# Two-layer network of attention, state-space scans, expert retrieval, mixers and feed-forward stages

A Trainium2 kernel in Tile, and a series of changes to it. Each change is traced through the code, then its result is given.

The kernel carries 256 tokens of width 1024 through two layers, with weights streamed from HBM in units of up to 1024 columns. Most fp32 matmul weights and activations are split by ScalarE and VectorE (GpSimd takes some) into a high and a low float32r part, and `mm3` and `down` sum three TensorE products of those parts in PSUM. PSUM holds four `acc` banks mainly for residual sums, two `mm` banks and two `tr` banks; `norm_T` normalises, scales and transposes a residual (or the context) into the next matmul operand. Generators such as `ada`, `topk`, `gates` and `v_blocks` are interleaved in code order, so that modulation vectors and expert weights are produced beside the matmuls. Tracked reads and writes, the slot counts of each tag and the release of a tile after its last access order the engines.

## The inputs

The reference program's inputs, by name, type and shape:

~~~text
x: float32 [1, 256, 1024]
norm1_g: float32 [1, 1024]
w_in: float32 [1, 1024, 11296]
q_norm_g: float32 [1, 64]
k_norm_g: float32 [1, 64]
conv_w: float32 [1, 4, 4096]
conv_b: float32 [1, 4096]
dt_bias: float32 [1, 32]
a_log: float32 [1, 32]
d_skip: float32 [1, 32]
ssd_norm_g: float32 [1, 2048]
w_attn_o: float32 [1, 1024, 1024]
w_ssd_o: float32 [1, 2048, 1024]
w_out: float32 [1, 1024, 1024]
norm2_g: float32 [1, 1024]
w_peer_q: float32 [1, 1024, 2048]
peer_keys1: float32 [1, 8, 128, 128]
peer_keys2: float32 [1, 8, 128, 128]
peer_u: float32 [1, 16384, 1024]
peer_v: float32 [1, 16384, 1024]
c_2: float32 [1, 1024]
ctx_2: float32 [1, 256, 1024]
c_ctx_2: float32 [1024]
ada_w_2: float32 [2, 1024, 6144]
ada_b_2: float32 [2, 6144]
norm_mix_w_2: float32 [2, 1024]
norm_ffn_w_2: float32 [2, 1024]
ev_w_in_2: float32 [1, 1024, 4096]
ev_w_out_2: float32 [1, 1024, 1024]
na_rpb_2: float32 [1, 8, 15, 31]
hg_lb_logits_2: float32 [2, 2, 512]
hg_norm_w_2: float32 [1, 512]
od_w_in_2: float32 [1, 1024, 3072]
od_conv_w_2: float32 [1, 3, 1024]
od_conv_b_2: float32 [1, 1024]
od_w_out_2: float32 [1, 1024, 1024]
ffn_w_up_2: float32 [2, 1024, 5632]
ffn_conv_w_2: float32 [2, 3, 2816]
ffn_conv_b_2: float32 [2, 2816]
ffn_w_down_2: float32 [2, 2816, 1024]
final_norm_w_2: float32 [1024]
~~~

## The kernel

This version passes the check below. Parts that the changes do not touch are left out, as marked.

~~~python
import itertools
from contextlib import ExitStack
import numpy as np
import concourse.bass as bass
from concourse import mybir
F32 = mybir.dt.float32
F32R = mybir.dt.float32r
BF = mybir.dt.bfloat16
I32 = mybir.dt.int32
U32 = mybir.dt.uint32
AF = mybir.ActivationFunctionType
OP = mybir.AluOpType
AX = mybir.AxisListType
D = 1024
T = 256
EPS = 1e-6
NEG = -1e30
FF = 2816
def constants():
    i = np.arange(128)
    t = np.arange(T)
    dist = np.concatenate([i[:, None] - t[None, :128], 128 + i[:, None] - t[None, :]], 1).astype(np.float32)
# ... lines 23 to 34 left out
    win = np.tile(win, (2, 1))
    rowmask = (i[:, None] // 32 == np.arange(4)[None, :]).astype(np.float32)
    sel = np.tile(np.eye(32, dtype=np.float32), (3, 1))
# ... lines 38 to 44 left out
def lay_out(name, a):
    return np.ascontiguousarray(a[..., ::-1] if name == "na_rpb_2" else a)
def program(tc, I, out, C, taps=None, upto=99):
    nc = tc.nc
    taps = taps or {}
    V, S, G, P, Q = nc.vector, nc.scalar, nc.gpsimd, nc.tensor, nc.sync
    def tap(name, ap):
        if name in taps:
            Q.dma_start(taps[name], ap)
    top = ExitStack()
    cst = top.enter_context(tc.tile_pool(name="cst", bufs=1, reuse_waits="tile"))
    psp = top.enter_context(tc.tile_pool(name="psp", bufs=2, space=bass.MemoryType.PSUM))
    stream = top.enter_context(tc.tile_pool(name="stream", bufs=3, reuse_waits="tile"))
    keep = top.enter_context(tc.tile_pool(name="keep", bufs=1, reuse_waits="tile"))
    class _W:
        pool = None
        def tile(self, *a, **k):
            return self.pool.tile(*a, **k)
    wrk = _W()
    mm_tags = [("mm",), 0]
    def ps_mm(shape=(128, 256)):
        mm_tags[1] += 1
        tag = mm_tags[0][mm_tags[1] % len(mm_tags[0])]
        return psp.tile(list(shape), F32, name=tag, bufs=4 if tag == "acc" else 2)
    def ps_tr(shape):
        return psp.tile(list(shape), F32, name="tr", bufs=2)
    def ps_acc(shape=(128, 512)):
        return psp.tile(list(shape), F32, name="acc", bufs=4)
    x0 = I["x"].rearrange("b (n p) d -> p (b n) d", p=128)
    ident = cst.tile([128, 128], F32, name="ident")
# ... lines 75 to 93 left out
    cols = cst.tile([128, pos], F32, name="cols")
    def load_stage(i, eng):
        st = wrk.tile([128, 128], F32, name="t256", bufs=3)
# ... lines 97 to 105 left out
    def put_stage(i, st, n):
        pt = ps_tr((128, 128))
        P.transpose(pt[:, :n], st[:n, :], ident[:n, :n])
        V.tensor_copy(cols[:, starts[i]:starts[i] + n], pt[:, :n])
    def col(name, i=0, n=1):
        key, idx = name.rstrip("0123456789"), name[len(name.rstrip("0123456789")):]
        stride = {"cw": (32,), "ab": (48, 8), "nm": (8,), "nf": (8,), "fw": (66, 22), "fb": (22,), "ow": (8,),
                  "lb": (8,)}.get(key, ())
        if name in colpos:
            key, idx = name, ""
        p = colpos[key] + sum(int(d) * w for d, w in zip(idx, stride)) + i
        return cols[:, p:p + n]
    ones = cst.tile([128, 8], F32, name="ones")
    V.memset(ones, 1.0)
    csil = cst.tile([128, 2, 8], F32, name="csil")
    def prepare_cols():
        for w, nm_ in enumerate(("c", "cc")):
            S.activation(csil[:, w], col(nm_, 0, 8), AF.Tanh, scale=0.5)
            V.scalar_tensor_tensor(csil[:, w], csil[:, w], 1.0, col(nm_, 0, 8), op0=OP.add, op1=OP.mult)
            V.tensor_scalar(csil[:, w], csil[:, w], 0.5, None, op0=OP.mult)
        V.tensor_scalar(col("cw", 0, 128), col("cw", 0, 128), 0.5, None, op0=OP.mult)
        V.tensor_scalar(col("cb", 0, 32), col("cb", 0, 32), 0.5, None, op0=OP.mult)
    rowed = {slot: nc.dram_tensor(f"row_{slot}", (8, 128), F32, kind="Internal").ap()
             for slot in (0, 2, 3, 5, 6, 8, 9, 11, 12, "s0", "s1", "s2", "s3", "s4")}
    msc = cst.tile([128, 5, 8], F32, name="msc")
    mods = cst.tile([128, 14, 8], F32, name="mods")
    def ada(l, chunks, width, raws, accs, prods):
        rawc, prodc, accc = itertools.cycle(raws), itertools.cycle(prods), itertools.cycle(accs)
        for j, dests in chunks:
            acc_ = [next(accc) for _ in dests]
            for k in range(8):
                for o in range(0, D, width):
                    raw = next(rawc)
                    Q.dma_start(raw, I["ada_w_2"][l, k * 128:(k + 1) * 128, j * D + o:j * D + o + width])
                    for (slot, w), a in zip(dests, acc_):
                        a = a[:, o:o + width]
                        if k == 0:
                            S.activation(a, raw, AF.Copy, scale=csil[:, w, k:k + 1])
                        else:
                            t = next(prodc)
                            S.activation(t, raw, AF.Copy, scale=csil[:, w, k:k + 1])
                            G.tensor_tensor(a, a, t, op=OP.add)
                    yield
            yield
            for (slot, w), a in zip(dests, acc_):
                for q in range(2):
                    pt = ps_tr((128, 4, 128))
                    for c in range(4):
                        P.transpose(pt[:, c], a[:, (4 * q + c) * 128:(4 * q + c) * 128 + 128], ident)
                    V.tensor_reduce(mods[:, slot, 4 * q:4 * q + 4], pt, axis=AX.X, op=OP.add)
                V.tensor_tensor(mods[:, slot], mods[:, slot], col(f"ab{l}{j}", 0, 8), op=OP.add)
            yield
            for slot, w in dests:
                to_row(slot, mods[:, slot])
    def to_row(slot, src):
        if slot in rowed:
            pt = ps_tr((8, 128))
            P.transpose(pt, src, ident)
            row8 = cst.tile([8, 128], F32, name="row8", bufs=2)
            V.tensor_copy(row8, pt)
            Q.dma_start(rowed[slot], row8)
    def row(dst, slot):
        Q.dma_start(dst, bass.AP(tensor=rowed[slot].tensor, offset=0, ap=[[0, 128], [1, D]]))
    def bcast_row(ap, n):
        return bass.AP(tensor=ap.tensor, offset=ap.offset, ap=[[0, 128], [1, n]])
    pool_every = [0, 0]
    after = []
    def held():
        st = ExitStack()
        for ins in after:
            st.enter_context(tc.issue_after(ins.ins))
        return st
    def split(raw, hi, lo, weights=False):
        S.activation(hi, raw, AF.Copy)
        eng = V
        if weights and pool_every[0]:
            pool_every[1] += 1
            eng = V if pool_every[1] % pool_every[0] else G
        eng.tensor_tensor(lo, raw, hi.bitcast(F32), op=OP.subtract)
    def mm3(ps, a, b, start, stop):
        ah, al = a
        bh, bl = b
        P.matmul(ps, ah, bh, start=start, stop=False)
        P.matmul(ps, ah, bl, start=False, stop=False)
        P.matmul(ps, al, bh, start=False, stop=stop)
    turns = {}
    def widen(pool=None, raw=0, parts=0):
        for kind, n in (("wraw", raw), ("whi", parts), ("wlo", parts)):
            turns[kind] = itertools.cycle([(pool, kind + "x", n)] * n + [(stream, kind, 3)] * 3)
    widen()
    def buf(kind):
        pool, name, n = next(turns[kind])
        return pool.tile([128, 1024], F32 if kind == "wraw" else F32R, name=name, bufs=n)
    def unit(dram):
        raw = buf("wraw")
        if len(dram.shape) == 3:
            raw = raw[:, :dram.shape[1] * dram.shape[2]].rearrange("p (k c) -> p k c", k=dram.shape[1])
        Q.dma_start(raw, dram)
        return raw
    def hilo():
        return buf("whi"), buf("wlo")
    def load_up(W, c0, n=256):
        units = []
        for u in range(2):
            raw = unit(W[u * 512:u * 512 + 512, c0:c0 + n].rearrange("(k p) c -> p k c", p=128))
            hi, lo = (t[:, :4 * n].rearrange("p (k c) -> p k c", k=4) for t in hilo())
            with held():
                split(raw, hi, lo, True)
            units.append((hi, lo))
        return units
    def load_dn(W, k0, gate=None, n=2, bufs=()):
        units = []
        for u in range(n):
            raw = unit(W[(k0 + u) * 128:(k0 + u + 1) * 128])
            hi, lo = bufs[u] if u < len(bufs) else hilo()
            with held():
                if gate is not None:
                    G.tensor_tensor(raw, raw, gate, op=OP.mult)
                split(raw, hi, lo, gate is None)
            units.append((hi, lo))
        return units
    def up_T(units, cg, h, ps, k0=0, nk=8, start=True, stop=True):
        for k in range(nk):
            hi, lo = units[k // 4]
            cs = slice(cg * 128, cg * 128 + 128)
            mm3(ps, (hi[:, k % 4, cs], lo[:, k % 4, cs]), (h[0][:, k0 + k], h[1][:, k0 + k]),
                start and k == 0, stop and k == nk - 1)
    def up_N(units, tt, h, ps):
        for k in range(8):
            hi, lo = units[k // 4]
            ts = slice(tt * 128, tt * 128 + 128)
            mm3(ps, (h[0][:, k, ts], h[1][:, k, ts]), (hi[:, k % 4], lo[:, k % 4]), k == 0, k == 7)
    def down(units, hk, acc, start, stop, free=False, tts=(0, 1)):
        n = len(units)
        steps = [(tt, u, (0, 1)) for u in range(n) for tt in tts]
        if stop:
            steps = [(0, u, (0, 1)) for u in range(n)] + [(1, u, (hf,)) for hf in range(2) for u in range(n)]
        def emit():
            for tt, u, halves in steps:
                hi, lo = units[u]
                ts = slice(tt * 128, tt * 128 + 128)
                ah, al = hk[u][0][:, ts], hk[u][1][:, ts]
                st_, sp_ = start and u == 0, stop and u == n - 1
                for hf in halves:
                    fs = slice(hf * 512, hf * 512 + 512)
                    P.matmul(acc[tt][hf], ah, hi[:, fs], start=st_, stop=False, skip_group_check=free)
                    P.matmul(acc[tt][hf], ah, lo[:, fs], start=False, stop=False, skip_group_check=free)
                for hf in halves:
                    fs = slice(hf * 512, hf * 512 + 512)
                    P.matmul(acc[tt][hf], al, hi[:, fs], start=False, stop=sp_ and not free, skip_group_check=free)
        if stop:
            with tc.manual_schedule(engines={mybir.EngineType.PE}):
                emit()
        else:
            emit()
    def start_acc(acc, x, stop=False):
        for tt in range(2):
            for hf in range(2):
                P.matmul(acc[tt][hf], ident, x[:, tt, hf * 512:hf * 512 + 512], start=True, stop=stop)
    def new_acc():
        return [[ps_acc() for _ in range(2)] for _ in range(2)]
    def rsqrt(v, mul, add):
        n = v.shape[-1]
        V.tensor_scalar(v, v, mul, add, op0=OP.mult, op1=OP.add)
        t = wrk.tile([128, 2, n], F32, name=f"rq{n}")
        y = wrk.tile([128, n], F32, name=f"ry{n}")
# ... lines 272 to 276 left out
            V.scalar_tensor_tensor(v if it == 2 else y, t[:, 1], 1.5, y, op0=OP.add, op1=OP.mult)
    def warm(src):
        S.activation(wrk.tile([128, 1], F32, name="warm"), src, AF.Sqrt, scale=0.0, bias=ones[:, 0:1])
    def rms_rstd(src, eps=EPS):
        ss = wrk.tile([128, 2], F32, name="ss", bufs=4)
        for hf in range(2):
            S.activation(wrk.tile([128, 512], BF, name="junk"), src(hf), AF.Square, accum_out=ss[:, hf:hf + 1])
        V.tensor_scalar(ss[:, 0:1], ss[:, 0:1], 1.0 / D, eps, op0=OP.mult, op1=OP.add)
        S.activation(ss[:, 1:2], ss[:, 1:2], AF.Sqrt, scale=1.0 / D, bias=ss[:, 0:1])
        V.reciprocal(ss[:, 1:2], ss[:, 1:2])
        return ss[:, 1:2]
    def norm_T(src, h, scale, shift=None, scr=None, eps=EPS):
        fs = [slice(0, 512), slice(512, 1024)]
        for tt in range(2):
            ts = slice(tt * 128, tt * 128 + 128)
            t = scr[tt] if scr else wrk.tile([128, D], F32, name="scr")
            if shift is not None:
                for hf in range(2):
                    V.tensor_tensor(t[:, fs[hf]], src(tt, hf), scale[:, fs[hf]], op=OP.mult)
            rs = rms_rstd(lambda hf: src(tt, hf), eps)
            for hf in range(2):
                if shift is None:
                    V.scalar_tensor_tensor(t[:, fs[hf]], src(tt, hf), rs, scale[:, fs[hf]], op0=OP.mult, op1=OP.mult)
                else:
                    V.scalar_tensor_tensor(t[:, fs[hf]], t[:, fs[hf]], rs, shift[:, fs[hf]], op0=OP.mult, op1=OP.add)
            for hf in range(2):
                pt = ps_tr((128, 4, 128))
                for k in range(4):
                    P.transpose(pt[:, k], t[:, hf * 512 + k * 128:hf * 512 + k * 128 + 128], ident)
                ks = slice(4 * hf, 4 * hf + 4)
                last = [S.activation(h[0][:, ks, ts], pt, AF.Copy),
                        V.tensor_tensor(h[1][:, ks, ts], pt, h[0][:, ks, ts].bitcast(F32), op=OP.subtract)]
        after[:] = last
    def halves(x):
        return lambda tt, hf: x[:, tt, hf * 512:hf * 512 + 512]
    def nat_T(src, h, nchunk, scale=None):
        for c in range(nchunk):
            pt = ps_tr((128, 256))
            for tt in range(2):
                P.transpose(pt[:, tt * 128:tt * 128 + 128], src(tt, c), ident)
            if scale is None:
                S.activation(h[0][:, c], pt, AF.Copy)
                V.tensor_sub(h[1][:, c], pt, h[0][:, c].bitcast(F32))
            else:
                raw = wrk.tile([128, 256], F32, name="t256", bufs=3)
# ... lines 322 to 324 left out
    def mix(main, side, per=1):
        for _ in main:
            for _ in range(per):
                next(side, None)
        for _ in side:
            pass
    b1 = ExitStack()
    late = b1.enter_context(tc.tile_pool(name="late1", bufs=1, reuse_waits="tile"))
    mem = b1.enter_context(tc.tile_pool(name="mem1", bufs=1, reuse_waits="tile"))
    wrk.pool = b1.enter_context(tc.tile_pool(name="wrk1", bufs=2, reuse_waits="tile"))
    widen(b1.enter_context(tc.tile_pool(name="str1", bufs=1, reuse_waits="tile")), 2, 1)
    Win = I["w_in"][0]
    x = mem.tile([128, 4, D], F32, name="xs")
# ... lines 338 to 344 left out
    h1 = (mem.tile([128, 8, T], F32R, name="h1h"), mem.tile([128, 8, T], F32R, name="h1l"))
# ... lines 346 to 348 left out
    alibi = mem.tile([128, 384], F32, name="alibi")
    G.dma_start(alibi, C["alibi"])
    causf = wrk.tile([128, 128], F32, name="t256", bufs=3)
    G.dma_start(causf, C["causal"])
    caus = mem.tile([128, 128], BF, name="caus")
    V.tensor_copy(caus, causf)
    dtw = late.tile([128, 4 * D], F32, name="xdt")
    tri = dtw[:, 0:128]
    V.tensor_scalar(tri, causf, 1.0, 0.0, op0=OP.add, op1=OP.max)
    identb = mem.tile([128, 128], BF, name="identb")
    V.tensor_copy(identb, ident)
    self_ = wrk.tile([96, 32], F32, name="t256", bufs=3)
    G.dma_start(self_, C["sel"])
    selb = mem.tile([96, 32], BF, name="selb")
    V.tensor_copy(selb, self_)
    dtb = mem.tile([32, 1], F32, name="dtb")
    G.dma_start(dtb, I["dt_bias"].rearrange("a h -> h a"))
    alog = mem.tile([128, 32], F32, name="alog")
    S.dma_start(alog, bcast_row(I["a_log"], 32))
    dsk = mem.tile([128, 32], F32, name="dsk")
    G.dma_start(dsk, bcast_row(I["d_skip"], 32))
    mm_tags[0] = ("mm", "mm", "acc")
    qkT = late.tile([128, 2, 8, T], F32, name="A16")
    vN = late.tile([128, 2, D], F32, name="B8")
    for which in range(2):
        qn = keep.tile([128, 2, D], F32, name="C8")
        r16 = wrk.tile([128, 2, 16], F32, name="r16")
        for pc in range(4):
            un = load_up(Win, which * D + pc * 256)
            for tt in range(2):
# ... lines 379 to 381 left out
                sq = wrk.tile([128, 256], F32, name="t256", bufs=3)
# ... lines 383 to 408 left out
    atn = keep.tile([128, 2, D], F32, name="C8")
    def attention():
        slopes = np.exp2(-8.0 * np.arange(1, 17, dtype=np.float32) / np.float32(16)).astype(np.float32)
        def weights(h):
# ... lines 413 to 418 left out
            s = wrk.tile([128, 384], F32, name="s")
            V.scalar_tensor_tensor(s, alibi, float(slopes[h]), sc, op0=OP.mult, op1=OP.add)
            nm = wrk.tile([128, 2], F32, name="nm")
            V.tensor_reduce(nm[:, 0:1], s[:, 0:128], axis=AX.X, op=OP.max, negate=True)
            V.tensor_reduce(nm[:, 1:2], s[:, 128:384], axis=AX.X, op=OP.max, negate=True)
            sm = wrk.tile([128, 2], F32, name="sm")
# ... lines 425 to 428 left out
        def values(h, s, sm):
# ... lines 430 to 432 left out
            pT = wrk.tile([128, 384], F32, name="pT")
# ... lines 434 to 449 left out
    bcT = mem.tile([128, 2, 8, T], F32, name="bcT")
    xs = mem.tile([128, 2, 2 * D], F32, name="xs")
    dtN = mem.tile([128, 2, 2, 32], F32, name="dtN")
    ac3 = mem.tile([96, T], BF, name="ac3")
    def dt_path():
# ... lines 455 to 496 left out
        b2 = wrk.tile([32, T], BF, name="db", bufs=1)
# ... lines 498 to 500 left out
    def conv_chunk(ps, ch):
        acc = wrk.tile([128, T], F32, name="cacc", bufs=3)
        S.activation(acc, ps, AF.Identity, scale=col("cw3", ch), bias=col("cb", ch))
        for j in (2, 1, 0):
            o = 3 - j
            V.scalar_tensor_tensor(acc[:, o:], ps[:, :T - o], col(f"cw{j}", ch), acc[:, o:],
                                   op0=OP.mult, op1=OP.add)
        return acc
    later = []
    def conv_tail(ch, acc):
# ... lines 511 to 513 left out
        th = wrk.tile([128, T], F32, name="t256", bufs=3).rearrange("p (t c) -> p t c", t=2)
# ... lines 515 to 522 left out
    def flush():
        while later:
            conv_tail(*later.pop(0))
    def conv_piece(pc):
        un = load_up(Win, 5 * D + pc * 256)
        for cg in range(2):
# ... lines 529 to 532 left out
            if ch >= 16:
                th = wrk.tile([128, T], F32, name="t256", bufs=3)
# ... lines 535 to 538 left out
    gT = late.tile([128, 2, 8, T], F32, name="gT")
    def gate_piece(g, pc):
        un = load_up(Win, 9 * D + 32 + g * D + pc * 256)
        for cg in range(2):
            ps = ps_mm()
            up_T(un, cg, h1, ps)
            S.activation(gT[:, g, pc * 2 + cg], ps, AF.Tanh, scale=0.5)
# ... lines 546 to 554 left out
    xdt = late.tile([128, 2, 2 * D], F32, name="xdt")
# ... lines 556 to 568 left out
    zN = late.tile([128, 2, 2 * D], F32, name="A16")
    aT = (late.tile([128, 8, T], F32R, name="aTh"), late.tile([128, 8, T], F32R, name="B8"))
    mm_tags[0] = ("mm",)
    def decays(h, cbs):
# ... lines 573 to 578 left out
        m = wrk.tile([128, 384], F32, name="s")
# ... lines 580 to 583 left out
    def outputs(h, yo, m):
        hs = slice(h * 64, h * 64 + 64)
        os_ = slice((h % 8) * 64, (h % 8) * 64 + 64)
        P.matmul(yo[0][:, os_], m[:, 0:128], xdt[:, 0, hs], start=True, stop=True)
        P.matmul(yo[1][:, os_], m[:, 128:256], xdt[:, 0, hs], start=True, stop=False)
        P.matmul(yo[1][:, os_], m[:, 256:384], xdt[:, 1, hs], start=False, stop=True)
    def ssd_scan():
        yo = None
        for g in range(8):
# ... lines 593 to 599 left out
            cbs = wrk.tile([128, 384], F32, name="cbs")
# ... lines 601 to 612 left out
            if g % 2 == 1:
                fs = slice((g - 1) * 256, (g + 1) * 256)
                for tt in range(2):
                    V.tensor_tensor(xs[:, tt, fs], yo[tt], xs[:, tt, fs], op=OP.add)
                    V.tensor_tensor(xs[:, tt, fs], xs[:, tt, fs], zN[:, tt, fs], op=OP.mult)
                    ss = wrk.tile([128, 2], F32, name="ss2", bufs=4)
                    scr = wrk.tile([128, 256], F32, name="t256", bufs=3)
# ... lines 620 to 627 left out
    def branch_a(pc):
        un = load_up(Wao, pc * 256)
        for cg in range(2):
            c = pc * 2 + cg
            ps = ps_mm()
            up_T(un, cg, aT, ps)
            V.scalar_tensor_tensor(gT[:, 0, c], gT[:, 0, c], 1.0, ps, op0=OP.add, op1=OP.mult)
# ... lines 635 to 656 left out
    yT = (late.tile([128, 16, T], F32R, name="xdt"), late.tile([128, 16, T], F32R, name="A16"))
    nat_T(lambda tt, c: xs[:, tt, c * 128:(c + 1) * 128], yT, 16, scale=lambda c: col("sg", c))
    mT = (late.tile([128, 8, T], F32R, name="aTh"), late.tile([128, 8, T], F32R, name="B8"))
    for pc in range(4):
        pss = [ps_mm(), ps_mm()]
        for kh in range(2):
            un = load_up(Wso[kh * D:(kh + 1) * D], pc * 256)
            for cg in range(2):
                up_T(un, cg, yT, pss[cg], k0=8 * kh, start=kh == 0, stop=kh == 1)
        for cg in range(2):
            c = pc * 2 + cg
            V.scalar_tensor_tensor(gT[:, 1, c], gT[:, 1, c], 1.0, pss[cg], op0=OP.add, op1=OP.mult)
            V.tensor_tensor(gT[:, 1, c], gT[:, 1, c], gT[:, 0, c], op=OP.add)
            V.tensor_copy(mT[0][:, c], gT[:, 1, c])
            V.tensor_sub(mT[1][:, c], gT[:, 1, c], mT[0][:, c].bitcast(F32))
    tap("mT", gT[:, 1])
    x1d = nc.dram_tensor("x1_scratch", (2, 128, D), F32, kind="Internal").ap()
    x = keep.tile([128, 2, D], F32, name="C8")
    Q.dma_start(x, x0)
    acc = new_acc()
    V.tensor_scalar(x, x, 2.0, None, op0=OP.mult)
    start_acc(acc, x)
    extra = [late.tile([128, 4, D], F32R, name=n) for n in ("xdt", "A16")]
    tail = load_dn(I["w_out"][0], 4, None, 4, [(extra[0][:, u], extra[1][:, u]) for u in range(4)])
    for k0 in (0, 2):
        un = load_dn(I["w_out"][0], k0)
        down(un, [(mT[0][:, k0 + u], mT[1][:, k0 + u]) for u in range(2)], acc, False, False)
    widen()
    Wq = I["w_peer_q"][0]
    def q_unit(c):
        raw = unit(Wq[:, c * 128:(c + 1) * 128].rearrange("(k p) c -> p k c", p=128)).rearrange("p k c -> p (k c)")
        hi, lo = hilo()
        with held():
            split(raw, hi, lo)
        return hi, lo
    qu = [q_unit(0), q_unit(1)]
    warm(mT[0][:, 7, T - 1:].bitcast(F32))
    down(tail, [(mT[0][:, 4 + u], mT[1][:, 4 + u]) for u in range(4)], acc, False, True)
    b1.close()
    b2 = ExitStack()
    big = b2.enter_context(tc.tile_pool(name="big", bufs=1, reuse_waits="tile"))
    wrk.pool = b2.enter_context(tc.tile_pool(name="wrk2", bufs=2, reuse_waits="tile"))
    half0 = ExitStack()
    A = [half0.enter_context(tc.tile_pool(name="half0", bufs=1, side="right", reuse_waits="tile")), big]
    A = [A[i].tile([128, 64, T], F32, name=f"A{i}") for i in range(2)]
    xh = (big.tile([128, 8, T], F32R, name="xnh"), big.tile([128, 8, T], F32R, name="xnl"))
    blk = lambda b: A[b // 64][:, b % 64]
    flat = lambda b0, n: A[b0 // 64][:, b0 % 64:b0 % 64 + n].rearrange("p a b -> p (a b)")
    sc = flat(112, 16).rearrange("p (t c k) -> p t c k", t=2, c=16)
    kT = flat(104, 8).rearrange("p (c k) -> p c k", c=16)
    kraw = flat(96, 8).rearrange("p (s h d) -> p s h d", s=2, h=8)
    eqs = [flat(88, 8), flat(80, 8)]
    for s_, nm in enumerate(("peer_keys1", "peer_keys2")):
        S.dma_start(kraw[:, s_], I[nm][0].rearrange("h k d -> k h d"))
    sl8 = flat(80, 12)
    nrow = sl8[:, 2 * D:3 * D]
    Q.dma_start(nrow, bcast_row(I["norm2_g"], D))
    norm_T(lambda tt, hf: acc[tt][hf], xh, nrow, scr=(sl8[:, 0:D], sl8[:, D:2 * D]), eps=4 * EPS)
    for tt in range(2):
        for hf in range(2):
            V.tensor_scalar(x[:, tt, hf * 512:hf * 512 + 512], acc[tt][hf], 0.5, None, op0=OP.mult)
        Q.dma_start(x1d[tt], x[:, tt])
    tap("x1", x)
    for h in range(8):
        pt = ps_tr((128, 256))
        for s_ in range(2):
            P.transpose(pt[:, s_ * 128:s_ * 128 + 128], kraw[:, s_, h], ident)
        S.activation(kT[:, 2 * h:2 * h + 2].rearrange("p c k -> p (c k)"), pt, AF.Copy)
    for c in range(16):
        hi, lo = qu.pop(0) if qu else q_unit(c)
        ps = ps_mm()
        for k in range(8):
            ks = slice(k * 128, k * 128 + 128)
            mm3(ps, (hi[:, ks], lo[:, ks]), (xh[0][:, k], xh[1][:, k]), k == 0, k == 7)
        qc = blk(62 + c % 2)
        S.activation(qc, ps, AF.Copy)
        pt = ps_tr((128, 256))
        for tt in range(2):
            P.matmul(pt[:, tt * 128:tt * 128 + 128], qc[:, tt * 128:tt * 128 + 128], kT[:, c], start=True, stop=True)
        V.tensor_copy(sc[:, :, c], pt.rearrange("p (t k) -> p t k", t=2))
    tap("sc", sc)
    wk = keep.tile([128, 4 * D], BF, name="C8")
    iT = wk[:, 0:1280].rearrange("p (j t) -> p j t", j=5)
    iox = wk[:, 1280:2304].rearrange("p (i t) -> p i t", t=8)
    eqw = wk[:, 2304:2816].rearrange("p (i t) -> p i t", t=8)
    oas = itertools.cycle([wk[:, 2816:3840].rearrange("p (i t) -> p i t", t=8),
                           wrk.tile([128, 128, 8], BF, name="oa", bufs=1)])
    iota = wk[:, 3840:4096].bitcast(F32)
    S.dma_start(iota, C["iota"])
    V.tensor_copy(iox, iota.unsqueeze(2).to_broadcast([128, 128, 8]))
    def topk():
        for tt in range(2):
            rg = flat(64 + 4 * tt, 4)
            v = rg[:, 0:256].rearrange("p (c k) -> p c k", c=16)
            ix = rg[:, 256:512].bitcast(U32).rearrange("p (c k) -> p c k", c=16)
            sv = rg[:, 512:640].rearrange("p (h k) -> p h k", h=8)
            px = rg[:, 640:768].bitcast(U32).rearrange("p (h k) -> p h k", h=8)
            s2 = flat(72, 1)[:, 0:128]
            cand = flat(73, 1)
            for h in range(8):
                for half in range(2):
                    c = 2 * h + half
                    s1 = sc[:, tt, c]
                    V.max(v[:, c, 0:8], s1)
                    V.max_index(ix[:, c, 0:8], v[:, c, 0:8], s1)
                    V.match_replace(s2, v[:, c, 0:8], s1, -3e38)
                    V.max(v[:, c, 8:16], s2)
                    V.max_index(ix[:, c, 8:16], v[:, c, 8:16], s2)
                yield
                V.tensor_tensor(cand.rearrange("p (a b) -> p a b", a=16),
                                v[:, 2 * h].unsqueeze(2).to_broadcast([128, 16, 16]),
                                v[:, 2 * h + 1].unsqueeze(1).to_broadcast([128, 16, 16]), op=OP.add)
                V.max(sv[:, h, 0:8], cand)
                V.max_index(px[:, h, 0:8], sv[:, h, 0:8], cand)
                V.match_replace(cand, sv[:, h, 0:8], cand, -3e38)
                V.max(sv[:, h, 8:16], cand)
                V.max_index(px[:, h, 8:16], sv[:, h, 8:16], cand)
                yield
            fx = rg[:, 768:1024].rearrange("p (c k) -> p c k", c=16)
            V.tensor_copy(fx, ix)
            ab = flat(74, 1).rearrange("p (s h k) -> p s h k", s=2, h=8)
            t0 = flat(75, 1).rearrange("p (s h k) -> p s h k", s=2, h=8)
            pxi = flat(76, 1).bitcast(U32).rearrange("p (s h k) -> p s h k", s=2, h=8)
            V.tensor_scalar(pxi[:, 0], px, 4, None, op0=OP.logical_shift_right)
            V.tensor_scalar(pxi[:, 1], px, 15, None, op0=OP.bitwise_and)
            V.tensor_copy(ab, pxi)
            sel = flat(75, 1).rearrange("p (s c) -> p s c", s=2)
            for s_ in range(2):
                eq = eqs[s_].rearrange("p (h k a) -> p h k a", h=8, k=16)
                V.tensor_tensor(eq, ab[:, s_].unsqueeze(3).to_broadcast([128, 8, 16, 16]),
                                iota[:, 0:16].unsqueeze(1).unsqueeze(1).to_broadcast([128, 8, 16, 16]),
                                op=OP.is_equal)
                yield
                V.tensor_tensor(eq, eq, fx[:, s_::2].unsqueeze(2).to_broadcast([128, 8, 16, 16]), op=OP.mult)
                yield
                V.tensor_reduce(sel[:, s_].rearrange("p (h k) -> p h k", h=8), eq, axis=AX.X, op=OP.add)
                yield
            gw = flat(77, 1)[:, 0:128].rearrange("p (h k) -> p h k", h=8)
            V.tensor_tensor(gw, sv, sv[:, :, 0:1].to_broadcast([128, 8, 16]), op=OP.subtract)
            S.activation(gw, gw, AF.Exp)
            r8 = flat(77, 1)[:, 128:136]
            V.tensor_reduce(r8, gw, axis=AX.X, op=OP.add)
            V.reciprocal(r8, r8)
            V.tensor_tensor(gw, gw, r8.unsqueeze(2).to_broadcast([128, 8, 16]), op=OP.mult)
            pt = ps_tr((128, 384))
            for j, src in enumerate((sel[:, 0], sel[:, 1], gw.rearrange("p h k -> p (h k)"))):
                P.transpose(pt[:, j * 128:j * 128 + 128], src, ident)
            ts = slice(tt * 128, tt * 128 + 128)
            V.tensor_copy(iT[:, 0:3, ts], pt.rearrange("p (j t) -> p j t", j=3))
            rest = flat(78, 1)[:, 0:128]
            V.tensor_tensor(rest, pt[:, 256:384], iT[:, 2, ts], op=OP.subtract)
            V.tensor_copy(iT[:, 3, ts], rest)
            V.tensor_tensor(iT[:, 4, ts], rest, iT[:, 3, ts], op=OP.subtract)
            yield
    def gates(half):
        hs = slice(half * 64, half * 64 + 64)
        for t0 in range(0, T, 8):
            ts = slice(t0, t0 + 8)
            oa, eq = next(oas), eqw
            V.tensor_tensor(oa, iox, iT[:, 1, ts].unsqueeze(1).to_broadcast([128, 128, 8]), op=OP.is_equal)
            V.tensor_tensor(eq, iox[:, hs], iT[:, 0, ts].unsqueeze(1).to_broadcast([128, 64, 8]), op=OP.is_equal)
            ob = wrk.tile([128, 3, 64, 8], BF, name="ob")
            for j in range(3):
                V.tensor_tensor(ob[:, j], eq, iT[:, 2 + j, ts].unsqueeze(1).to_broadcast([128, 64, 8]), op=OP.mult)
            pg = ps_tr((128, 8, 64))
            for t in range(8):
                for j in range(3):
                    P.matmul(pg[:, t], oa[:, :, t], ob[:, j, :, t], start=j == 0, stop=j == 2)
            dst = A[half][:, :, ts]
            V.tensor_tensor(dst, dst, pg.rearrange("p t b -> p b t"), op=OP.mult)
            yield
    Ut, Vt = I["peer_u"][0], I["peer_v"][0]
    POOL_U = set(range(77, 128, 2))
    POOL_V = set(range(1, 64, 2))
    def u_trans(b):
# ... lines 832 to 839 left out
        for q in range(2):
            qs = slice(q * 512, q * 512 + 512)
            S.activation(hi[:, qs], pts[q], AF.Copy)
            if b in POOL_U:
                S.activation(raw[:, qs], pts[q], AF.Copy)
                G.tensor_tensor(lo[:, qs], raw[:, qs], hi[:, qs].bitcast(F32), op=OP.subtract)
            else:
                V.tensor_sub(lo[:, qs], pts[q], hi[:, qs].bitcast(F32))
        return hi, lo
    def u_blocks(b0, b1_):
        for b in range(b0, b1_):
# ... lines 851 to 854 left out
            for k in range(8):
                ks = slice(k * 128, k * 128 + 128)
                mm3(ps, (hi[:, ks], lo[:, ks]), (xh[0][:, k], xh[1][:, k]), k == 0, k == 7)
            S.activation(blk(b), ps, AF.Gelu)
            yield
    last_hi = [None]
    def v_split(b):
        raw = unit(Vt[b * 128:(b + 1) * 128])
        hi, lo = hilo()
        last_hi[0] = S.activation(hi, raw, AF.Copy)
        (G if b in POOL_V else V).tensor_tensor(lo, raw, hi.bitcast(F32), op=OP.subtract)
        return hi, lo
    def v_blocks(b0, b1_):
        for b in range(b0, b1_):
            vs = vt.pop(b)
            if b < 127:
                vt[b + 1] = v_split(b + 1)
            wh = wrk.tile([128, T], F32R, name="wwh", bufs=2)
            wl = wrk.tile([128, T], F32R, name="wwl", bufs=2)
            split(blk(b), wh, wl)
            down([vs], [(wh, wl)], acc, False, b == 127)
            yield
    def both(*gens):
        live = [iter(g) for g, _ in gens]
        cnt = [0.0] * len(gens)
        while live:
            for i, (g, rate) in enumerate(gens):
                cnt[i] += rate
                while cnt[i] >= 1:
                    cnt[i] -= 1
                    next(g, None)
            yield
# ... lines 887 to 904 left out
            next(g0, None)
    for _ in g0:
        pass
    xx = [unit(x1d[tt]) for tt in range(2)]
    vt[0] = v_split(0)
    acc = new_acc()
    for tt in range(2):
        for hf in range(2):
            P.matmul(acc[tt][hf], ident, xx[tt][:, hf * 512:hf * 512 + 512], start=True, stop=False)
    at, pt_ = big.tile([128, 2, D], F32, name="xnh"), big.tile([128, 2, D], F32, name="xnl")
    ada1 = ada(1, [(j, [(6 + j, 0)]) for j in range(6)], D, [pt_[:, 0], pt_[:, 1]], [at[:, 0]], [at[:, 1]])
    g1 = gates(1)
# ... lines 917 to 921 left out
    half0.close()
    def scales(i, slot, w):
        V.scalar_tensor_tensor(msc[:, i], mods[:, slot], 1.0, col(w, 0, 8), op0=OP.add, op1=OP.mult)
        to_row(f"s{i}", msc[:, i])
    st = ExitStack()
    early = st.enter_context(tc.tile_pool(name="early", bufs=1, side="right", reuse_waits="tile"))
    F = early.tile([128, 2, 2, 2, 2, T], F32, name="F")
    Ff = F.rearrange("p a b c d t -> p (a b c d t)").rearrange("p (n d) -> p n d", d=D)
    cx = early.tile([128, 2, D], F32, name="n8")
    Q.dma_start(cx, I["ctx_2"].rearrange("b (n p) d -> p (b n) d", p=128))
    hc = (early.tile([128, 8, T], F32R, name="hch"), early.tile([128, 8, T], F32R, name="hcl"))
    def context():
        row(Ff[:, 2], "s4")
        row(Ff[:, 3], 12)
        with tc.issue_after(last_hi[0].ins):
            norm_T(halves(cx), hc, Ff[:, 2], Ff[:, 3], scr=(Ff[:, 0], Ff[:, 1]))
        after.clear()
        row(Ff[:, 2], "s0")
        row(Ff[:, 3], 0)
    for i, _ in enumerate(v_blocks(64, 128)):
        if i % 5 in (1, 3):
            next(ada1, None)
        if i in (4, 6, 8):
            scales(*((0, 1, "nm0"), (1, 4, "nf0"), (4, 13, "nm0"))[i // 2 - 2])
        if i == 20:
            context()
    Wev = I["ev_w_in_2"][0]
    first = [load_up(Wev, 512)]
    for _ in ada1:
        pass
    scales(2, 7, "nm1")
    scales(3, 10, "nf1")
    b2.close()
    b3 = ExitStack()
    class Pools:
        def __init__(self, st, first=None, theirs="", **names):
            self.pools = {k: st.enter_context(tc.tile_pool(name=k, bufs=1, reuse_waits="tile")) for k in names}
            self.names = {n: k for k, ns in names.items() for n in ns.split()}
            self.pools[""] = first
            self.names.update((n, "") for n in theirs.split())
        def tile(self, shape, dt, name):
            return self.pools[self.names.get(name, "mem")].tile(shape, dt, name=name)
    def conv3(dst, src, wn, bn, ch):
        first = S.activation(dst, src, AF.Identity, scale=col(wn + "1", ch), bias=col(bn, ch))
        V.scalar_tensor_tensor(dst[:, 1:], src[:, :T - 1], col(wn + "0", ch), dst[:, 1:], op0=OP.mult, op1=OP.add)
        V.scalar_tensor_tensor(dst[:, :T - 1], src[:, 1:], col(wn + "2", ch), dst[:, :T - 1], op0=OP.mult, op1=OP.add)
        return first
    def hid_tiles():
        return (wrk.tile([128, T], F32R, name="hdh", bufs=6), wrk.tile([128, T], F32R, name="hdl", bufs=6))
    class Units:
        def __init__(self, *loads):
            self.loads, self.got = loads, {}
        def __getitem__(self, i):
            if i not in self.got:
                self.got[i] = self.loads[i]()
            return self.got[i]
    class Stage:
        def __init__(self, n, ups, down_, slots):
            self.n, self.ups, self.down_, self.slots = n, ups, down_, slots
            self.units = self.load(0)
        def load(self, g):
            W, cs = self.ups
            return Units(*[lambda c=c: load_up(W, c + g * 256) for c in cs],
                         lambda: load_dn(self.down_, 2 * g, self.grow))
        def rows(self):
            r = wrk.tile([128, 2, D], F32, name="rows")
            row(r[:, 0], self.slots[0])
            row(r[:, 1], self.slots[1])
            self.grow = wrk.tile([128, D], F32, name="grow")
            row(self.grow, self.slots[2])
            self.r = r
        def run(self, after_=None):
            h = (mem.tile([128, 8, T], F32R, name="hh"), mem.tile([128, 8, T], F32R, name="hl"))
# ... lines 995 to 1017 left out
    class Ffn(Stage):
        def __init__(self, l, slots):
            self.l = l
            super().__init__(FF // 256, (I["ffn_w_up_2"][l], (0, FF)), I["ffn_w_down_2"][l], slots)
        def make(self, un, h, cg, ch):
            ps = ps_mm()
            up_T(un[0], cg, h, ps)
            a = wrk.tile([128, T], F32, name="ca", bufs=3)
# ... lines 1026 to 1031 left out
    class Mixer(Stage):
        def __init__(self, slots):
            super().__init__(4, (I["od_w_in_2"][0], (D, 2 * D, 0)), I["od_w_out_2"][0], slots)
        def make(self, un, h, cg, ch):
            ps = ps_mm()
            up_T(un[0], cg, h, ps)
            c = wrk.tile([128, T], F32, name="cc", bufs=3)
# ... lines 1039 to 1042 left out
            a = wrk.tile([128, T], F32, name="ca", bufs=3)
# ... lines 1044 to 1050 left out
    wrk.pool = st.enter_context(tc.tile_pool(name="wrk4", bufs=2, reuse_waits="tile"))
    widen(st.enter_context(tc.tile_pool(name="str4", bufs=1, reuse_waits="tile")), 1, 1)
    h = (mem.tile([128, 8, T], F32R, name="hh"), mem.tile([128, 8, T], F32R, name="hl"))
    first.append(load_up(Wev, 768))
    norm_T(lambda tt, hf: acc[tt][hf], h, Ff[:, 2], Ff[:, 3], scr=(Ff[:, 0], Ff[:, 1]))
    x = keep.tile([128, 2, D], F32, name="C8")
# ... lines 1057 to 1060 left out
    lbc = wrk.tile([128, 3, 8], F32, name="lbc", bufs=1)
# ... lines 1062 to 1070 left out
    def mt(shape, name, dt=F32):
        return mem.tile(list(shape), dt, name=name)
# ... lines 1073 to 1086 left out
    grow = mem.tile([128, D], F32, name="grow")
# ... lines 1088 to 1099 left out
    mixn = mem.tile([128, 2, D], F32, name="n8")
    def copy_T(dst, scale=1.0):
        def put(ps, i):
            S.activation(dst[:, i], ps, AF.Copy, scale=scale)
        return put
    def gate_T(d, which):
        def put(ps, i):
            o = F[:, d, i // 2, which, i % 2]
            S.activation(o, ps, AF.Tanh, scale=0.5)
            j = d * 4 + i
            V.tensor_scalar(o, o, lbc[:, 2, j:j + 1], lbc[:, 1, j:j + 1], op0=OP.mult, op1=OP.add)
        return put
    def silu(o, ps):
        S.activation(o, ps, AF.Tanh, scale=0.5)
        V.scalar_tensor_tensor(o, o, 1.0, ps, op0=OP.add, op1=OP.mult)
# ... lines 1115 to 1127 left out
    def copy_N(dst):
        return lambda ps, tt, cs: S.activation(dst[:, tt, cs], ps, AF.Copy)
    def gate_N(ps, tt, cs):
        silu(gN[:, tt, cs], ps)
        G.tensor_tensor(gN[:, tt, cs], gN[:, tt, cs], nw[:, cs], op=OP.mult)
    def nattn():
        base = I["na_rpb_2"]
        def load_bias(hd):
            raw = wrk.tile([128, 2, 256], F32, name="braw", bufs=1)
# ... lines 1137 to 1142 left out
            bias = wrk.tile([128, 2, 256], F32, name="bias")
# ... lines 1144 to 1147 left out
        def weights(hd, tt, bias):
# ... lines 1149 to 1153 left out
            s = wrk.tile([128, 512], F32, name="s")
            V.tensor_tensor(s[:, 0:256], sc_[:, 0:256], bias[:, tt], op=OP.add)
            S.activation(s[:, 256:512], sc_[:, 256:512], AF.Copy)
            nm = wrk.tile([128, 1], F32, name="nm")
            V.tensor_reduce(nm, s, axis=AX.X, op=OP.max, negate=True)
            sm = wrk.tile([128, 1], F32, name="sm")
# ... lines 1160 to 1162 left out
        def values(hd, tt, s, sm):
# ... lines 1164 to 1167 left out
            pT = wrk.tile([128, 512], F32, name="pT")
# ... lines 1169 to 1185 left out
    LF, KD = {}, {}
    def logs(d):
        LF[d] = mem.tile([128, 2, 2, 2, T], F32, name=("lf", "hch")[d])
        S.activation(LF[d].rearrange("p a b c t -> p (a b c t)"), F[:, d].rearrange("p a b c t -> p (a b c t)"), AF.Ln,
                     scale=-1.0, bias=1.0)
    flat3 = lambda t: t.rearrange("p a b c -> p (a b c)")
    def decay(d, pc):
# ... lines 1193 to 1197 left out
        e = wrk.tile([128, 2, 2, T], F32, name="e", bufs=1)
# ... lines 1199 to 1234 left out
    def queries(d, pc):
        V.tensor_tensor(LF[d][:, pc, 1], LF[d][:, pc, 1], hq[:, 2 * pc:2 * pc + 2], op=OP.mult)
    def hgrn(mixH):
        def states(hd, d):
# ... lines 1239 to 1248 left out
            et = wrk.tile([128, 512], F32, name="et")
            S.activation(et.rearrange("p (v n) -> p v n", n=8), tots[d][pc][:, hh].unsqueeze(1).to_broadcast([128, 64, 8]),
                         AF.Exp)
            for vh in range(2):
# ... lines 1253 to 1262 left out
                sv = wrk.tile([128, 512], F32, name="sv", bufs=3)
# ... lines 1264 to 1267 left out
        def by_chunk(hd):
            ivm[hd] = []
            for tt, name in enumerate(("s", "pT")):
                t = wrk.tile([128, 512], F32, name=name).rearrange("p (v n) -> p v n", n=4)
                G.tensor_tensor(t, iv[:, tt, hd * 128:hd * 128 + 128].unsqueeze(2).to_broadcast([128, 128, 4]),
                                rmask.unsqueeze(1).to_broadcast([128, 128, 4]), op=OP.mult)
                ivm[hd].append(t)
        def outputs(hd, d, at_, st_, qe):
# ... lines 1276 to 1289 left out
            ss = wrk.tile([128, 2], F32, name="ss4")
            scr = wrk.tile([128, 512], BF, name="junk")
# ... lines 1292 to 1353 left out
    def out_att(tt):
        acc[tt] = [ps_acc(), ps_acc()]
        for hf in range(2):
            P.matmul(acc[tt][hf], ident, x[:, tt, hf * 512:hf * 512 + 512], start=True, stop=True)
        for u in range(4):
            down(ua[u:u + 1], [(mixA[0][:, u], mixA[1][:, u])], acc, False, False, True, (tt,))
            yield
# ... lines 1361 to 1379 left out
    wrk.pool = st.enter_context(tc.tile_pool(name="wrk5", bufs=2, reuse_waits="tile"))
    widen(st.enter_context(tc.tile_pool(name="str5", bufs=1, reuse_waits="tile")), 3, 7)
    fw = mem.tile([128, D], F32, name="fw")
# ... lines 1383 to 1387 left out
    for tt in range(2):
        scr = wrk.tile([128, D], F32, name="scr")
# ... lines 1390 to 1397 left out
def kernel(**inputs):
# ... lines 1399 to 1403 left out
    for group, prefix, aps in ((inputs, "in_", I), (constants(), "const_", C)):
        for name, a in group.items():
            a = lay_out(name, a)
            arrays[prefix + name] = a
            aps[name] = nc.dram_tensor(prefix + name, a.shape, mybir.dt.from_np(a.dtype), kind="ExternalInput").ap()
    out = nc.dram_tensor("out_0", (1, T, D), F32, kind="ExternalOutput").ap()
# ... lines 1410 to 1414 left out
~~~

## The check

Each version is built for the chip and then run in the instruction-level simulator with its race detector on. The run must end, and the outputs must be finite and agree with the reference within bounds. A version can fail by a data race (a PSUM bank conflict among them), a semaphore race, a deadlock, NaN or inf, wrong values, a read of memory that it has not written, or a refusal by the build. The simulator fills memory that was never written with NaN and refuses most reads of bytes that still belong to an earlier tile. Tile gives a tile its slot at its first write; tiles of one tag take their slots in the order in which the code first writes them, while other ready work may be reordered; a deadlock over slots is found when the kernel is built.

## Change 1, to the kernel above

~~~diff
--- before.py
+++ after.py
@@ -857,11 +857,10 @@
                 mm3(ps, (hi[:, ks], lo[:, ks]), (xh[0][:, k], xh[1][:, k]), k == 0, k == 7)
             S.activation(blk(b), ps, AF.Gelu)
             yield
-    last_hi = [None]
     def v_split(b):
         raw = unit(Vt[b * 128:(b + 1) * 128])
         hi, lo = hilo()
-        last_hi[0] = S.activation(hi, raw, AF.Copy)
+        S.activation(hi, raw, AF.Copy)
         (G if b in POOL_V else V).tensor_tensor(lo, raw, hi.bitcast(F32), op=OP.subtract)
         return hi, lo
     def v_blocks(b0, b1_):
@@ -905,12 +904,11 @@
             next(g0, None)
     for _ in g0:
         pass
-    xx = [unit(x1d[tt]) for tt in range(2)]
+    xx = big.tile([128, 2, D], F32, name="xnh")
+    Q.dma_start(xx, x1d.rearrange("n p d -> p n d"))
+    acc = new_acc()
+    start_acc(acc, xx)
     vt[0] = v_split(0)
-    acc = new_acc()
-    for tt in range(2):
-        for hf in range(2):
-            P.matmul(acc[tt][hf], ident, xx[tt][:, hf * 512:hf * 512 + 512], start=True, stop=False)
     at, pt_ = big.tile([128, 2, D], F32, name="xnh"), big.tile([128, 2, D], F32, name="xnl")
     ada1 = ada(1, [(j, [(6 + j, 0)]) for j in range(6)], D, [pt_[:, 0], pt_[:, 1]], [at[:, 0]], [at[:, 1]])
     g1 = gates(1)
@@ -927,14 +925,16 @@
     early = st.enter_context(tc.tile_pool(name="early", bufs=1, side="right", reuse_waits="tile"))
     F = early.tile([128, 2, 2, 2, 2, T], F32, name="F")
     Ff = F.rearrange("p a b c d t -> p (a b c d t)").rearrange("p (n d) -> p n d", d=D)
+    scales(0, 1, "nm0")
+    scales(1, 4, "nf0")
+    scales(4, 13, "nm0")
     cx = early.tile([128, 2, D], F32, name="n8")
     Q.dma_start(cx, I["ctx_2"].rearrange("b (n p) d -> p (b n) d", p=128))
     hc = (early.tile([128, 8, T], F32R, name="hch"), early.tile([128, 8, T], F32R, name="hcl"))
     def context():
         row(Ff[:, 2], "s4")
         row(Ff[:, 3], 12)
-        with tc.issue_after(last_hi[0].ins):
-            norm_T(halves(cx), hc, Ff[:, 2], Ff[:, 3], scr=(Ff[:, 0], Ff[:, 1]))
+        norm_T(halves(cx), hc, Ff[:, 2], Ff[:, 3], scr=(Ff[:, 0], Ff[:, 1]))
         after.clear()
         row(Ff[:, 2], "s0")
         row(Ff[:, 3], 0)
~~~

The change loads `xx` into a `big` tile named `xnh`, seeds `acc` before `v_split(0)`, adds three `scales` calls ahead of the last `v_blocks` loop, which keeps its own three, and drops `issue_after` from `context`. Two things are to be checked: whether the `xnh` slot passes from `xh[0]` to `xx` to `at` only after each one's last read, and whether `mods` slots 1, 4 and 13 are final when `scales` reads them.

`xh[0]` takes 8·256·4 = 8,192 bytes per partition. `xx` and `at`, both `[128, 2, D]` in F32, take the same, and all three share the one `xnh` slot of `big`. `xh[0]` is read by the `mm3` calls of the query loop and of `u_blocks`, which need weights and PSUM slots but never `xx`. A slot is released only after every access of its tile, so the DMA into `xx` follows the last of those matmuls. `xx` is read by the four matmuls of `start_acc`, and the `k == 0` activation of `ada`, the first write of `at`, waits for them. Every wait points backwards.

`scales` reads `mods` slots 1, 4 and 13. Between the new calls and the old ones at `i` = 4, 6 and 8, the only writer of `mods` is `next(ada1, None)`, whose slots are `6 + j`, that is 6 to 11. The three slots hold the same values at both points, so the loop's own calls write the same `msc` values and rows again. Rows `s4` and `s0` are stored before `context` reads them at `i == 20`. `issue_after` gave queue order only; the data edges of `norm_T` on `cx`, `Ff` and `hc` remain.

Verdict: it passes the check.

Result: the version passed the check.

## Change 2, to the kernel above

~~~diff
--- before.py
+++ after.py
@@ -277,10 +277,12 @@
             V.scalar_tensor_tensor(v if it == 2 else y, t[:, 1], 1.5, y, op0=OP.add, op1=OP.mult)
     def warm(src):
         S.activation(wrk.tile([128, 1], F32, name="warm"), src, AF.Sqrt, scale=0.0, bias=ones[:, 0:1])
-    def rms_rstd(src, eps=EPS):
+    def rms_rstd(src, eps=EPS, also=None):
         ss = wrk.tile([128, 2], F32, name="ss", bufs=4)
         for hf in range(2):
             S.activation(wrk.tile([128, 512], BF, name="junk"), src(hf), AF.Square, accum_out=ss[:, hf:hf + 1])
+            if also:
+                also(hf)
         V.tensor_scalar(ss[:, 0:1], ss[:, 0:1], 1.0 / D, eps, op0=OP.mult, op1=OP.add)
         S.activation(ss[:, 1:2], ss[:, 1:2], AF.Sqrt, scale=1.0 / D, bias=ss[:, 0:1])
         V.reciprocal(ss[:, 1:2], ss[:, 1:2])
@@ -290,10 +292,8 @@
         for tt in range(2):
             ts = slice(tt * 128, tt * 128 + 128)
             t = scr[tt] if scr else wrk.tile([128, D], F32, name="scr")
-            if shift is not None:
-                for hf in range(2):
-                    V.tensor_tensor(t[:, fs[hf]], src(tt, hf), scale[:, fs[hf]], op=OP.mult)
-            rs = rms_rstd(lambda hf: src(tt, hf), eps)
+            rs = rms_rstd(lambda hf: src(tt, hf), eps, shift is not None and
+                          (lambda hf: V.tensor_tensor(t[:, fs[hf]], src(tt, hf), scale[:, fs[hf]], op=OP.mult)))
             for hf in range(2):
                 if shift is None:
                     V.scalar_tensor_tensor(t[:, fs[hf]], src(tt, hf), rs, scale[:, fs[hf]], op0=OP.mult, op1=OP.mult)
~~~

The change moves the scale multiply of `norm_T` into `rms_rstd` through an `also` callback, so that each half's multiply is issued after that half's Square. Two things are to be checked: whether the Square and the multiply reading the same `acc` bank are kept apart in time, and whether both halves of `t` hold the product for the current `tt` before the shift step reads them.

An `acc` tile is `[128, 512]` in F32, which is 2,048 bytes or one whole PSUM bank, and `bufs=4` gives the four tiles four banks. For each half, the `AF.Square` activation and then the `also` multiply read `src(tt, hf)`. The PSUM page of the Trainium skill says that ScalarE and VectorE on one bank and quadrant together collide, read against read included. Both instructions access the same tile, and same-bank accesses are serialised, so the multiply starts after its Square has completed. The Square of half 1 reads another bank. Neither instruction needs the other's output, so no circle arises.

`rms_rstd` calls `also(hf)` for 0 and 1 before it returns `rs`. The lambda runs inside the same `tt` iteration, so it binds this iteration's `t` and `tt`. `fs[0]` and `fs[1]` cover columns 0 to 511 and 512 to 1023, all of `t`. The shift step is traced after both writes and is held behind them by its reads of `t`. With `shift` None, `also` is False and `t` is written straight from `src`.

Verdict: it passes the check.

Result: the version passed the check.

## Change 3, to the kernel above

~~~diff
--- before.py
+++ after.py
@@ -146,7 +146,6 @@
                             S.activation(t, raw, AF.Copy, scale=csil[:, w, k:k + 1])
                             G.tensor_tensor(a, a, t, op=OP.add)
                     yield
-            yield
             for (slot, w), a in zip(dests, acc_):
                 for q in range(2):
                     pt = ps_tr((128, 4, 128))
@@ -154,8 +153,6 @@
                         P.transpose(pt[:, c], a[:, (4 * q + c) * 128:(4 * q + c) * 128 + 128], ident)
                     V.tensor_reduce(mods[:, slot, 4 * q:4 * q + 4], pt, axis=AX.X, op=OP.add)
                 V.tensor_tensor(mods[:, slot], mods[:, slot], col(f"ab{l}{j}", 0, 8), op=OP.add)
-            yield
-            for slot, w in dests:
                 to_row(slot, mods[:, slot])
     def to_row(slot, src):
         if slot in rowed:
~~~

The change removes two `yield` statements from `ada`, so a chunk's transposes, reductions and `to_row` calls run in one step together with the next chunk's first load. Two things are to be checked: whether every `mods` slot and `rowed` row is written in code order before `scales` or `row` reads it, and whether the `tr` and `row8` slots taken in that longer step can always be freed.

With `width` equal to `D`, `ada1` yields once for each of eight loads per chunk. Counting chunks from 0, the kernel above reached a chunk's transposes in call 10c + 10 and its `to_row` in call 10c + 11; both now come in call 8c + 9. A removed `yield` only lets the generator go further per call, so each `mods` slot and `rowed` row is written no later than it was for the same number of calls. `for _ in ada1:` drains the rest before `scales(2, 7, "nm1")` and `scales(3, 10, "nf1")`. The next chunk's `k == 0` activation overwrites `a` in the same step, but it stands after the transposes and waits for their reads.

One destination takes two `tr` tiles and, where its slot is in `rowed`, a third; the tag has two slots. The first two are each freed by a `tensor_reduce`, which reads four transposes of `a`. Filling `a` takes DMA, ScalarE and GpSimd work that uses no `tr` slot. The third is freed by the copy into `row8`, and each of the two `row8` slots by its own store, so every holder can finish.

Verdict: it passes the check.

Result: the version passed the check.

## Change 4, to the kernel above

~~~diff
--- before.py
+++ after.py
@@ -676,11 +676,11 @@
     acc = new_acc()
     V.tensor_scalar(x, x, 2.0, None, op0=OP.mult)
     start_acc(acc, x)
-    extra = [late.tile([128, 4, D], F32R, name=n) for n in ("xdt", "A16")]
+    uns = [load_dn(I["w_out"][0], k0) for k0 in (0, 2)]
+    extra = [mem.tile([128, 4, D], F32R, name=n) for n in ("xs", "bcT")]
     tail = load_dn(I["w_out"][0], 4, None, 4, [(extra[0][:, u], extra[1][:, u]) for u in range(4)])
     for k0 in (0, 2):
-        un = load_dn(I["w_out"][0], k0)
-        down(un, [(mT[0][:, k0 + u], mT[1][:, k0 + u]) for u in range(2)], acc, False, False)
+        down(uns[k0 // 2], [(mT[0][:, k0 + u], mT[1][:, k0 + u]) for u in range(2)], acc, False, False)
     widen()
     Wq = I["w_peer_q"][0]
     def q_unit(c):
@@ -689,6 +689,7 @@
         with held():
             split(raw, hi, lo)
         return hi, lo
+    nrow = unit(bcast_row(I["norm2_g"], D))
     qu = [q_unit(0), q_unit(1)]
     warm(mT[0][:, 7, T - 1:].bitcast(F32))
     down(tail, [(mT[0][:, 4 + u], mT[1][:, 4 + u]) for u in range(4)], acc, False, True)
@@ -697,31 +698,24 @@
     big = b2.enter_context(tc.tile_pool(name="big", bufs=1, reuse_waits="tile"))
     wrk.pool = b2.enter_context(tc.tile_pool(name="wrk2", bufs=2, reuse_waits="tile"))
     half0 = ExitStack()
+    xh = (big.tile([128, 8, T], F32R, name="xnh"), big.tile([128, 8, T], F32R, name="xnl"))
     A = [half0.enter_context(tc.tile_pool(name="half0", bufs=1, side="right", reuse_waits="tile")), big]
     A = [A[i].tile([128, 64, T], F32, name=f"A{i}") for i in range(2)]
-    xh = (big.tile([128, 8, T], F32R, name="xnh"), big.tile([128, 8, T], F32R, name="xnl"))
     blk = lambda b: A[b // 64][:, b % 64]
     flat = lambda b0, n: A[b0 // 64][:, b0 % 64:b0 % 64 + n].rearrange("p a b -> p (a b)")
-    sc = flat(112, 16).rearrange("p (t c k) -> p t c k", t=2, c=16)
-    kT = flat(104, 8).rearrange("p (c k) -> p c k", c=16)
-    kraw = flat(96, 8).rearrange("p (s h d) -> p s h d", s=2, h=8)
+    sc = flat(96, 16).rearrange("p (t c k) -> p t c k", t=2, c=16)
+    kT = flat(88, 8).rearrange("p (c k) -> p c k", c=16)
     eqs = [flat(88, 8), flat(80, 8)]
     for s_, nm in enumerate(("peer_keys1", "peer_keys2")):
-        S.dma_start(kraw[:, s_], I[nm][0].rearrange("h k d -> k h d"))
-    sl8 = flat(80, 12)
-    nrow = sl8[:, 2 * D:3 * D]
-    Q.dma_start(nrow, bcast_row(I["norm2_g"], D))
-    norm_T(lambda tt, hf: acc[tt][hf], xh, nrow, scr=(sl8[:, 0:D], sl8[:, D:2 * D]), eps=4 * EPS)
-    for tt in range(2):
-        for hf in range(2):
-            V.tensor_scalar(x[:, tt, hf * 512:hf * 512 + 512], acc[tt][hf], 0.5, None, op0=OP.mult)
-        Q.dma_start(x1d[tt], x[:, tt])
+        G.dma_start(kT[:, s_::2], I[nm])
+    norm_T(lambda tt, hf: acc[tt][hf], xh, nrow, scr=(x[:, 0], x[:, 1]), eps=4 * EPS)
+    x = flat(80, 8).rearrange("p (t d) -> p t d", t=2)
+    with held():
+        for tt in range(2):
+            S.activation(x[:, tt, 0:512], acc[tt][0], AF.Copy, scale=0.5)
+            V.tensor_scalar(x[:, tt, 512:1024], acc[tt][1], 0.5, None, op0=OP.mult)
+            Q.dma_start(x1d[tt], x[:, tt])
     tap("x1", x)
-    for h in range(8):
-        pt = ps_tr((128, 256))
-        for s_ in range(2):
-            P.transpose(pt[:, s_ * 128:s_ * 128 + 128], kraw[:, s_, h], ident)
-        S.activation(kT[:, 2 * h:2 * h + 2].rearrange("p c k -> p (c k)"), pt, AF.Copy)
     for c in range(16):
         hi, lo = qu.pop(0) if qu else q_unit(c)
         ps = ps_mm()
~~~

The change preloads `uns`, moves `extra` to `mem`, loads `nrow` through `unit`, fills `kT` directly by DMA, and rearranges `xh`, `sc`, `kT` and `x` in their buffers. Two things are to be checked: whether `I[nm]` matches `kT[:, s_::2]` in shape and puts the contraction axis on partitions, and whether the `wraw` slot of `nrow` stays intact until `norm_T` finishes without blocking `q_unit`.

The removed load read `I[nm][0].rearrange("h k d -> k h d")`, so `I[nm]` is (1, 8, 128, 128) over head, key and coordinate. `kT[:, s_::2]` is 128 partitions by 8 by 128. Each side lists 131,072 elements, and the copy pairs them in row-major order: partition p, index h, column k receives element 1024p + 128h + k. Partition 1, index 0, column 0 thus gets head 0, key 8, coordinate 0. The score matmul contracts partitions of `qc`, which carry the query coordinate, so that place needs head 0, key 0, coordinate 1. `lay_out` reverses only `na_rpb_2`, and the `P.transpose` calls that put coordinates on partitions are gone.

After `widen()` the tag `wraw` has three slots: one for `nrow`, two for `qu`. `norm_T` reads `nrow` four times and the slot is released after the last read. `q_unit(2)` can take the slot that the first `split` frees, which needs nothing from this `norm_T`. That place holds.

Every `sc` value is then a product with the wrong key numbers, `topk` picks and weights the wrong experts, and the output departs far from the reference.

Verdict: it gives wrong values.

Result: the version gave wrong values.

~~~text
output 0 (1, 256, 1024): relative error 7.430e-01 (under 2e-2 is asked for); farthest at (0, 215, 570): 65.55174255371094 for -3.706287384033203
~~~
